# A change to a kernel

A Trainium2 kernel in raw Bass. Each change is traced through the code before it is run; then its result is given, and at the end why.

## The inputs

From the reference program:

~~~python
D_MODEL = 1024
BATCH = 1
SEQ = 256
DEPTH = 2
HEAD_DIM = 64
EPS = 1e-6
A_HEADS = 8
A_PATTERNS = ((128, 1), (512, 4), (2048, 16))
B_Q_HEADS = 8
B_KV_HEADS = 2
B_GROUP = B_Q_HEADS // B_KV_HEADS
B_WINDOW = 128
ATTN_BLOCK = 128
ROPE_THETA = 500000.0
ROT_DIM = HEAD_DIM // 4
C_HEADS = 8
C_KEY_DIM = D_MODEL // C_HEADS
C_VAL_DIM = D_MODEL // C_HEADS
C_CHUNK = 64
D_FF = (7 * D_MODEL) // 2
N_EXPERTS = 8
TOP_K = 2
MOE_BLOCK = 128
N_EVEN = (DEPTH + 1) // 2
N_ODD = DEPTH // 2
A_WIDTH = A_HEADS * HEAD_DIM
B_Q_WIDTH = B_Q_HEADS * HEAD_DIM
B_KV_WIDTH = B_KV_HEADS * HEAD_DIM
IN_ATTN = 3 * A_WIDTH + B_Q_WIDTH + 2 * B_KV_WIDTH
MIX_ATTN = A_WIDTH + B_Q_WIDTH
C_K_WIDTH = C_HEADS * C_KEY_DIM
C_V_WIDTH = C_HEADS * C_VAL_DIM
IN_REC = 2 * C_K_WIDTH + 2 * C_V_WIDTH
kernel_name = "hybrid_dilated_swa_hgrn2_moe"
~~~

The reference program's inputs, by name, type and shape:

~~~text
x: float32 [1, 256, 1024]
positions: int32 [1, 256]
g_mix: float32 [2, 1024]
g_ffn: float32 [2, 1024]
g_final: float32 [1024]
w_in_attn: float32 [1, 1024, 2304]
w_out_attn: float32 [1, 1024, 1024]
attn_sinks: float32 [1, 8]
w_in_rec: float32 [1, 1024, 4096]
rec_lower_bounds: float32 [2, 1024]
rec_norm_g: float32 [1, 1024]
w_out_rec: float32 [1, 1024, 1024]
w_gate_dense: float32 [1, 1024, 3584]
w_up_dense: float32 [1, 1024, 3584]
w_down_dense: float32 [1, 3584, 1024]
w_router: float32 [1, 1024, 8]
w_gate_moe: float32 [1, 8, 1024, 3584]
w_up_moe: float32 [1, 8, 1024, 3584]
w_down_moe: float32 [1, 8, 3584, 1024]
~~~

## The kernel

This version passes the check below. Parts that the changes do not touch are left out, as marked.

~~~python
from contextlib import ExitStack
import numpy as np
import concourse.bass as bass
from concourse import mybir
ALU = mybir.AluOpType
ACT = mybir.ActivationFunctionType
AX = mybir.AxisListType
F32 = mybir.dt.float32
F32R = mybir.dt.float32r
I32 = mybir.dt.int32
U32 = mybir.dt.uint32
U8 = mybir.dt.uint8
P = 128
TT = 2
TOK = P * TT
D = 1024
KC = D // P
# ... lines 18 to 24 left out
FF = 3584
NE = 8
CAP = 128
UNIT = 2048
BLK = 512
RAW = 7
SPL = 3
FB = FF // BLK
FCH = FF // P
FFN_UNITS = 4 * FB + FCH // 2
# ... lines 35 to 39 left out
GATE, UP, TR, YB = 0, 2, 4, 6
TB = (4, 5, 2, 3)
OB = (0, 1, 6, 7)
SB, PB, VB = (0, 1), 2, (4, 5)
QKT = (0, 1, 2, 3, 6, 7, 3)
OUT_A = ((3, 6), (7, 0))
# ... lines 46 to 48 left out
LAST = ((TR, TR + 1), (GATE, UP))
OUT_R = ((0, 1), (2, 3))
class Tally:
    def __init__(self):
        self.count, self.per, self.var = {}, {}, None
    def at(self, key, less=0):
        c = self.count.get(key, 0) - less
        p = self.per.get(key, 0)
        return c if self.var is None or not p else self.var * p + c
    def step(self, key, by=1):
        self.count[key] = self.count.get(key, 0) + by
        return self.at(key)
    def enter(self, var, per):
        self.var, self.per, self.start = var, per, dict(self.count)
# ... lines 63 to 66 left out
        self.count, self.var = dict(self.start), rounds
def spread(ap, dim, n):
    shape = list(ap.shape)
    assert shape[dim] == 1
    shape[dim] = n
    return ap.broadcast_to(shape)
# ... lines 73 to 75 left out
def build(nc, x, positions, g_mix, g_ffn, g_final, w_in_attn, w_out_attn, attn_sinks, w_in_rec,
# ... lines 77 to 79 left out
    with ctx:
        def sb(name, shape, dt=F32):
            return ctx.enter_context(nc.sbuf_tensor(name, shape, dt))
        def sem(name):
            return ctx.enter_context(nc.semaphore(name))
# ... lines 85 to 87 left out
        X = sb("X", [P, TT, D])
        U = sb("U", [P, TT, D])
        t_hi = sb("t_hi", [P, KC, TOK], F32R)
        t_lo = sb("t_lo", [P, KC, TOK], F32R)
        h_hi = sb("h_hi", [P, 2, BLK], F32R)
        h_lo = sb("h_lo", [P, 2, BLK], F32R)
        work = sb("work", [P, 13312])
        ident = sb("ident", [P, P])
        tri = sb("tri", [P, P])
        ones = sb("ones", [P, P])
        slots = sb("slots", [P, P])
        iota8 = sb("iota8", [P, 8])
# ... lines 100 to 106 left out
        ss = sb("ss", [P, 5, 8])
        rs_row = sb("rs_row", [P, TOK])
        ss16 = sb("ss16", [P, 3, TT, CH])
        dg = sb("dg", [P, CH * TT])
        epsc = sb("epsc", [P, 4])
# ... lines 112 to 118 stand in the diff
        rt = sb("rt", [P, 12, TT, 8])
# ... lines 120 to 127 stand in the diff
            return work[:, a:a + n]
        NH = 2 * AH + BH + 2 * KVH + AH
        proj = w_at(0, TT * NH * HD).rearrange("p (t h d) -> p t h d", t=TT, h=NH)
        qkT = w_at(4608, 13 * TOK).rearrange("p (c n) -> p c n", c=13)
        sc = w_at(7936, 3 * 384).rearrange("p (s n) -> p s n", s=3)
        pT = w_at(9088, 2 * 384).rearrange("p (s n) -> p s n", s=2)
        rp = w_at(9856, 4 * TT * 26 * 8).rearrange("p (s t h d) -> p s t h d", s=4, t=TT, h=26)
        mi = w_at(4608, 3 * 384).bitcast(I32).rearrange("p (s n) -> p s n", s=3)
        mf = w_at(4608 + 1152, 5 * 384).rearrange("p (s n) -> p s n", s=5)
        biasA = w_at(11520, 384)
        biasB = w_at(11904, 384)
        rows = work[0:56, 12288:12288 + P]
        qT = w_at(0, 2048)
        kT = w_at(2048, 2048)
        fT = w_at(4096, 2048)
        aT = w_at(8192, 2048)
        aX = w_at(10240, 1024)
        V = w_at(11264, 2048).rearrange("p (t n) -> p t n", t=TT)
        sq = w_at(0, 2048).rearrange("p (s n) -> p s n", s=4)
# ... lines 147 to 156 stand in the diff
        def proj_place(nb, t, src):
            first = (0, AH, 28, 2 * AH, 2 * AH + BH)[nb]
            if nb == 3:
                return (proj[:, t, first:first + 8, :].rearrange("p (j a) d -> p a j d", a=2),
                        src[:].rearrange("p (a j d) -> p a j d", a=2, j=4))
            h = 4 if nb == 4 else 8
            return proj[:, t, first:first + h, :], src[:, 0:h * HD].rearrange("p (h d) -> p h d", h=h)
        x_in, small_in, pos_in = sem("x_in"), sem("small_in"), sem("pos_in")
        row_in, wr_in, gf_in = sem("row_in"), sem("wr_in"), sem("gf_in")
        sinks = sem("sinks")
        loaded = [sem(f"loaded{i}") for i in range(RAW)]
        hi_done, lo_done = sem("hi_done"), sem("lo_done")
        unit_done = sem("unit_done")
        full = [sem(f"full{i}") for i in range(8)]
        free = [sem(f"free{i}") for i in range(8)]
        pool_seq, act_seq, dve_seq = sem("pool_seq"), sem("act_seq"), sem("dve_seq")
        consts = sem("consts")
        sq_done = sem("sq_done")
        rs_done = sem("rs_done")
        u_done = sem("u_done")
        sg_done = sem("sg_done")
        row_done = sem("row_done")
        th_done = sem("th_done")
        rope_r, rope_s = sem("rope_r"), sem("rope_s")
        rope_m = sem("rope_m")
        lb_e = sem("lb_e")
        lb_d = sem("lb_d")
        roped = sem("roped")
        mx_ready, ex_ready = sem("mx_ready"), sem("ex_ready")
        p_ready, pv_done, oh_done = sem("p_ready"), sem("pv_done"), sem("oh_done")
        fg_done = sem("fg_done")
        qk_done = sem("qk_done")
        tot_done = sem("tot_done")
        qp_done = sem("qp_done")
        lev_done = sem("lev_done")
        kr_done = sem("kr_done")
        osq_done, oss_done, ostd_done = sem("osq_done"), sem("oss_done"), sem("ostd_done")
        hh_done = sem("hh_done")
        wr_hi_d, wr_split = sem("wr_hi_d"), sem("wr_split")
# ... lines 196 to 202 stand in the diff
        stream = []
        for nb in range(4):
            stream += col_blocks(wa, nb * BLK, BLK)
        stream += [wa.rearrange("(k p) f -> p k f", p=P)[:, :, 4 * BLK:4 * BLK + 256]]
        out_a = [col_blocks(w_out_attn[0], nb * BLK, BLK) for nb in range(2)]
        stream += [out_a[nb][h] for h in range(2) for nb in range(2)]
        for b in range(FB):
            stream += col_blocks(w_gate_dense[0], b * BLK, BLK) + col_blocks(w_up_dense[0], b * BLK, BLK)
# ... lines 211 to 213 left out
        for first in (D, 0):
            stream += [narrow[:, :, first + 256 * j:first + 256 * j + 256] for j in range(4)]
        for first in (2 * D, 3 * D):
            for nb in range(2):
                stream += col_blocks(wrr, first + nb * BLK, BLK)
        for nb in range(2):
# ... lines 220 to 231 stand in the diff
            n = Tally()
            xv = x[0].rearrange("(t p) d -> p t d", p=P)
            sp.dma_start(X[:, 0, :], xv[:, 0, :]).then_inc(x_in, 16)
            sp.dma_start(rows[0:16, :], g_mix.rearrange("l (k p) -> (l k) p", p=P)).then_inc(small_in, 16)
            sp.dma_start(rows[16:32, :], g_ffn.rearrange("l (k p) -> (l k) p", p=P)).then_inc(small_in, 16)
            sp.dma_start(X[:, 1, :], xv[:, 1, :]).then_inc(x_in, 16)
            sp.dma_start(rows[32:40, :], rec_norm_g.rearrange("l (k p) -> (l k) p", p=P)).then_inc(small_in, 16)
            sp.dma_start(rows[40:56, :], rec_lower_bounds.rearrange("l (k p) -> (l k) p", p=P)).then_inc(small_in, 16)
            def load(src, k):
                seen = n.step("unit")
                if k >= RAW:
                    sp.wait_ge(lo_done, n.at("unit", RAW))
                shape = src.shape
                dst = raw[:, k % RAW, :]
# ... lines 246 to 249 left out
                sp.dma_start(dst, src).then_inc(loaded[k % RAW], 16)
# ... lines 251 to 262 left out
            sp.wait_ge(rounds_in, 1)
            before = sp.value_load(nrounds[0:1, 1:2], min_val=NE - 1, max_val=2 * NE - 1)
# ... lines 265 to 275 left out
            for t in range(TT):
                sp.wait_ge(out_done, t + 1)
                sp.dma_start(ov[:, t, :], outb[:, t, :]).then_inc(stored, 16)
            sp.wait_ge(stored, 16 * TT)
        @block.gpsimd
        def _(pool):
            pool.memset(ident[:], 0.0).then_inc(pool_seq, 1)
# ... lines 283 to 285 left out
            pool.memset(epsc[:, 1:2], float(np.pi / 2)).then_inc(consts, 1)
            pool.wait_ge(pool_seq, 2)
            pool.affine_select(out=ident[:], in_=ident[:], compare_op=ALU.not_equal, fill=1.0, base=0,
                               pattern=[[-1, P]], channel_multiplier=1).then_inc(consts, 1)
            pool.affine_select(out=tri[:], in_=tri[:], compare_op=ALU.is_gt, fill=0.0, base=0,
                               pattern=[[1, P]], channel_multiplier=-1).then_inc(consts, 1)
            pool.iota(slots[:], pattern=[[1, P]], base=1, channel_multiplier=0,
                      allow_small_or_imprecise_dtypes=True).then_inc(consts, 1)
            pool.iota(iota8[:], pattern=[[1, 8]], base=0, channel_multiplier=0,
                      allow_small_or_imprecise_dtypes=True).then_inc(consts, 1)
            pool.iota(mi[:, 0, 0:P], pattern=[[-1, P]], base=0, channel_multiplier=1).then_inc(consts, 1)
            pool.iota(mi[:, 0, P:3 * P], pattern=[[-1, TOK]], base=P, channel_multiplier=1).then_inc(consts, 1)
# ... lines 298 to 303 stand in the diff
                    w = 1024 >> (lev - 1)
                    below = tot[lev - 1][:, hf * w:(hf + 1) * w].rearrange("p (n two) -> p n two", two=2)
                    if lev > 1:
                        pool.wait_ge(tot_done, hf * (LEVELS - 1) + lev - 1)
                    pool.tensor_tensor(tot[lev][:, hf * w // 2:(hf + 1) * w // 2], below[:, :, 0],
                                       below[:, :, 1], ALU.mult).then_inc(tot_done, 1)
            pool.wait_ge(tot_done, 2 * (LEVELS - 1))
            for lev in range(LEVELS):
                for hf in range(2):
                    half = 1 << lev
                    pool.wait_ge(lev_done, 2 * lev + hf + 1)
                    kv = kT[:, hf * 1024:(hf + 1) * 1024].rearrange("p (n two h) -> p n two h", two=2, h=half)
                    tv = tot[lev][:, hf * (1024 >> lev):(hf + 1) * (1024 >> lev)].rearrange(
# ... lines 317 to 322 stand in the diff
            def link(ins):
                ins.then_inc(act_seq, 1)
                act.wait_ge(act_seq, n.step("seq"))
            def wait_full(b):
                n.step(f"fill{b}")
                act.wait_ge(full[b], n.step(f"full{b}"))
            def wait_units(k, *banks):
                saw_product(*banks)
                act.wait_ge(unit_done, unit_at(k))
            def unit_at(k):
                return k if n.var is None else n.var * FFN_UNITS + k
            def saw_product(*banks):
                for b in banks:
                    n.step(f"fill{b}")
            def drained(*banks):
                for b in banks:
                    act.wait_ge(free[b], n.at(f"fill{b}"))
            def saw(*banks):
                for b in banks:
                    n.step(f"fill{b}")
                    n.step(f"full{b}")
            def split_to(k):
                while n.count.get("u", 0) < k:
                    u = n.count["u"] = n.count.get("u", 0) + 1
                    n.step("unit")
                    r = (u - 1) % RAW
                    act.wait_ge(loaded[r], n.step(f"loaded{r}", 16))
                    if u > SPL:
                        act.wait_ge(unit_done, n.at("unit", SPL))
                    act.activation(w_hi[:, (u - 1) % SPL, :], raw[:, r, :], ACT.Copy).then_inc(hi_done, 1)
# ... lines 353 to 486 left out
            for j in range(4):
                split_to(55 + j + 1 + SPL)
                saw_product(j)
                drained(j)
                act.activation(fT[:, j * BLK:(j + 1) * BLK], fT[:, j * BLK:(j + 1) * BLK],
                               ACT.Sigmoid).then_inc(sg_done, 1)
            for j in range(4):
                split_to(59 + j + 1 + SPL)
                saw_product(4 + j)
                drained(4 + j)
                act.activation(qT[:, j * BLK:(j + 1) * BLK], qT[:, j * BLK:(j + 1) * BLK],
                               ACT.Silu).then_inc(sg_done, 1)
            for nb in range(4):
# ... lines 500 to 502 left out
                for t in range(TT):
                    act.activation((V if nb < 2 else U)[:, t, cs], bank[2 * nb % 4 + t][:],
                                   ACT.Copy if nb < 2 else ACT.Silu,
                                   scale=ss[:, 2, 4 + t:5 + t]).then_inc(free[2 * nb % 4 + t], 1)
# ... lines 507 to 523 left out
            next_stage(3, 24, U0, OUT_R[0] + OUT_R[1])
            saw(6)
            act.dma_start(gf[:], g_final.rearrange("(o n) -> o n", o=1).broadcast_to([P, D])).then_inc(gf_in, 16)
            saw(5, 4, 5)
            act.wait_ge(rt_d, 1)
            act.activation(rt[:, 5, :, 0:1], rt[:, 4, :, 0:1], ACT.Exp).then_inc(rt_e, 1)
            def gather_hi():
                for m, b in enumerate((GATE + 1, UP + 1)):
                    wait_full(b)
                    for c in range(4):
# ... lines 534 to 559 stand in the diff
                gather_hi()
                for g in range(2, 7):
# ... lines 562 to 569 stand in the diff
            for t in range(TT):
                saw(*LAST[t])
                drained(*LAST[t])
                link(act.activation(U[:, t, :], X[:, t, :], ACT.Square, accum_out=ss[:, 4, t:t + 1]))
                act.activation(ss[:, 4, 2 + t:3 + t], ss[:, 4, t:t + 1], ACT.Sqrt, scale=1.0 / D,
                               bias=epsc[:, 0:1]).then_inc(sq_done, 1)
        @block.vector
        def _(dve):
            n = Tally()
            def link(ins):
                ins.then_inc(dve_seq, 1)
                dve.wait_ge(dve_seq, n.step("seq"))
            def wait_full(b):
                n.step(f"fill{b}")
                dve.wait_ge(full[b], n.step(f"full{b}"))
            def wait_units(k, *banks):
                saw_product(*banks)
                dve.wait_ge(unit_done, unit_at(k))
            def unit_at(k):
                return k if n.var is None else n.var * FFN_UNITS + k
            def saw_product(*banks):
                for b in banks:
                    n.step(f"fill{b}")
            def drained(*banks):
                for b in banks:
                    dve.wait_ge(free[b], n.at(f"fill{b}"))
            def saw(*banks):
                for b in banks:
                    n.step(f"fill{b}")
                    n.step(f"full{b}")
            def split_to(k):
                while n.count.get("u", 0) < k:
                    u = n.count["u"] = n.count.get("u", 0) + 1
                    dve.wait_ge(hi_done, n.step("unit"))
                    s, r = (u - 1) % SPL, (u - 1) % RAW
                    dve.tensor_tensor(w_lo[:, s, :], raw[:, r, :], w_hi[:, s, :].bitcast(F32),
                                      ALU.subtract).then_inc(lo_done, 1)
# ... lines 607 to 610 left out
            def t_lo_part(gain, first=None):
                for j in range(4):
# ... lines 613 to 615 left out
                    dve.wait_ge(th_done, n.step("th", 2))
# ... lines 617 to 796 left out
            def add_to_x(t, nb, b):
                xb = X[:, t, nb * BLK:(nb + 1) * BLK]
# ... lines 799 to 816 left out
            for b in range(FB):
# ... lines 818 to 828 left out
                wait_units(base + 4 * b + 4, UP, UP + 1)
# ... lines 830 to 836 left out
            wait_units(base + FFN_UNITS, *ybank)
# ... lines 838 to 847 left out
            dve.tensor_copy(rs_row[:], bank[7][:, 0:TOK]).then_inc(free[7], 1)
            drained(7)
            def scale_rows(to, base, j, b):
                wait_units(base + j + 1, b)
                dve.tensor_tensor(to[:, j * BLK:(j + 1) * BLK].rearrange("p (c n) -> p c n", c=2),
                                  bank[b][:].rearrange("p (c n) -> p c n", c=2),
                                  spread(rs_row[:].rearrange("p (c n) -> p c n", c=1), 1, 2),
                                  ALU.mult).then_inc(free[b], 1)
            for j in range(4):
# ... lines 857 to 859 left out
                for c in range(2):
                    hd = 2 * j + c
                    fc = fT[:, hd * TOK:(hd + 1) * TOK]
                    link(dve.tensor_scalar(fc, fc, lbc[:, 6, hd:hd + 1], lbc[:, 5, hd:hd + 1], ALU.mult, ALU.add))
                    dve.tensor_scalar(kT[:, hd * TOK:(hd + 1) * TOK], fc, -1.0, 1.0, ALU.mult,
                                      ALU.add).then_inc(fg_done, 1)
            for j in range(4):
                split_to(59 + j + 1 + SPL)
# ... lines 868 to 873 stand in the diff
                dve.tensor_tensor(qT[:, js], qT[:, js], fT[:, js], ALU.mult).then_inc(qp_done, 1)
            def own():
                wait_full(4)
                dve.tensor_copy(dg[:], bank[4][:, 0:CH * TT]).then_inc(free[4], 1)
                drained(4)
                link(dve.tensor_tensor(aT[:].rearrange("p (n c) -> p n c", c=P),
                                       spread(ident[:].rearrange("p (o c) -> p o c", o=1), 1, CH * TT),
                                       spread(dg[:].rearrange("p (n o) -> p n o", o=1), 2, P), ALU.mult))
            def level(i, hf):
                lb = level_bank(i, hf)
                saw_product(lb)
                dve.wait_ge(lev_done, 2 * i + hf + 1)
                if i == LEVELS:
                    dve.tensor_copy(aX[:, hf * BLK:(hf + 1) * BLK], bank[lb][:]).then_inc(free[lb], 1)
# ... lines 888 to 894 left out
                at = aT[:, hf * 1024:(hf + 1) * 1024].rearrange("p (a n two h) -> p a n two h", a=8, two=2, h=half)
                mk = lev_mask[:, i, :].rearrange("p (a n two h) -> p a n two h", a=1, two=2, h=half)
                pb = bank[lb][:].rearrange("p (a n h) -> p a n h", a=8, h=half)
                if i:
                    drained(level_bank(i - 1, hf))
                dve.copy_predicated(at[:, :, :, 1, :], spread(mk[:, :, :, 1, :], 1, 8), pb).then_inc(free[lb], 1)
# ... lines 901 to 914 left out
            def o_sums(f4):
# ... lines 916 to 918 left out
                dve.reduce_sum(ss16[:, 0, t, 4 * hf:4 * hf + 4],
                               sq[:, f4, :].rearrange("p (h v) -> p h v", h=4), AX.X).then_inc(oss_done, 1)
            def o_scaled(f4):
# ... lines 922 to 930 left out
                ins.then_inc(free[OB[f4]], 1)
# ... lines 932 to 940 left out
            dve.tensor_copy(lgT[:], bank[6][0:2 * NE, 0:TOK]).then_inc(free[6], 1)
            inverse_rms(3)
            R = [rt[:, i] for i in range(12)]
            wait_full(5)
            dve.tensor_copy(R[0], bank[5][:, 0:16].rearrange("p (t e) -> p t e", t=TT)).then_inc(free[5], 1)
            drained(5)
            for t in range(TT):
                dve.max(R[1][:, t, :], R[0][:, t, :]).then_inc(dve_seq, 1)
            n.step("seq", 2)
            dve.wait_ge(dve_seq, n.at("seq"))
            for t in range(TT):
                dve.max_index(rti[:, t, :], R[1][:, t, :], R[0][:, t, :]).then_inc(dve_seq, 1)
            n.step("seq", 2)
            dve.wait_ge(dve_seq, n.at("seq"))
            link(dve.tensor_copy(R[2], rti[:]))
            for t in range(TT):
                for r in range(2):
                    dve.tensor_scalar(R[6 + r][:, t, :], iota8[:], R[2][:, t, r:r + 1], None,
                                      ALU.is_equal).then_inc(dve_seq, 1)
            n.step("seq", 4)
            dve.wait_ge(dve_seq, n.at("seq"))
            dve.tensor_tensor(R[8], R[6], R[7], ALU.add).then_inc(mask_done, 1)
# ... lines 963 to 965 left out
            for t in range(TT):
                dve.tensor_scalar(U[:, t, :], X[:, t, :], ss[:, 3, 4 + t:5 + t], None, ALU.mult).then_inc(u_done, 1)
# ... lines 968 to 970 left out
            dve.scalar_tensor_tensor(cols[:, :, 0:NE], pos, 1.0, R[8], ALU.add, ALU.mult).then_inc(free[4], 1)
            drained(4)
            for t in range(TT):
                dve.tensor_scalar(S[:, t, :], slots[:], cols[:, t, 0:1], None, ALU.is_equal).then_inc(s_done, 1)
            n.step("s", 2)
            wait_full(5)
            dve.reduce_max(cnt[:, 0:1], bank[5][:, 16:24], AX.X).then_inc(free[5], 1)
# ... lines 978 to 987 stand in the diff
            dve.wait_ge(rt_e, 1)
            link(dve.tensor_scalar(R[4][:, :, 1:2], R[5][:, :, 0:1], 1.0, None, ALU.add))
            link(dve.reciprocal(R[4][:, :, 2:3], R[4][:, :, 1:2]))
            link(dve.tensor_tensor(R[4][:, :, 3:4], R[5][:, :, 0:1], R[4][:, :, 2:3], ALU.mult))
            for t in range(TT):
                link(dve.tensor_scalar(R[9][:, t, :], R[6][:, t, :], R[4][:, t, 2:3], None, ALU.mult))
# ... lines 994 to 1004 stand in the diff
                    dve.wait_ge(th_done, n.step("th", 4))
                    for c in range(4):
                        k = 4 * m + c
                        ins = dve.scalar_tensor_tensor(
# ... lines 1009 to 1032 stand in the diff
                        for g in range(2):
                            hidden_lo(g)
                    split_to(U0 + 4 * b + 7)
# ... lines 1036 to 1057 stand in the diff
            for t in range(TT):
                drained(*LAST[t])
                dve.wait_ge(sq_done, 5 + t)
                link(dve.reciprocal(ss[:, 4, 4 + t:5 + t], ss[:, 4, 2 + t:3 + t]))
                dve.scalar_tensor_tensor(outb[:, t, :], X[:, t, :], ss[:, 4, 4 + t:5 + t], gf[:], ALU.mult,
                                         ALU.mult).then_inc(out_done, 1)
        @block.tensor
        def _(pe):
            n = Tally()
            def open_bank(b):
                last = n.at(f"fill{b}")
                n.step(f"fill{b}")
                if not (isinstance(last, int) and last == 0):
                    pe.wait_ge(free[b], last)
            def drained(*banks):
                for b in banks:
                    pe.wait_ge(free[b], n.at(f"fill{b}"))
            def unit():
                s = n.count.get("u", 0) % SPL
                n.count["u"] = n.count.get("u", 0) + 1
                pe.wait_ge(lo_done, n.step("unit"))
# ... lines 1079 to 1083 left out
            def transposes(rows_of, halves=((), ())):
                for j in range(4):
                    if j % 2 == 0:
                        drained(*halves[j // 2])
                    open_bank(TB[j])
                    for c in range(2):
                        for t in range(TT):
                            k = 2 * j + c
                            last = pe.transpose(bank[TB[j]][:, c * TOK + t * P:c * TOK + (t + 1) * P],
                                                rows_of[:, t, k * P:(k + 1) * P], ident[:])
                    last.then_inc(full[TB[j]], 1)
            def cols_block(banks, tiles, n_cols=BLK, units=2, fresh=()):
                for b in banks:
                    open_bank(b)
                for h in range(units):
                    if fresh:
                        drained(*fresh[h * len(fresh) // 2:(h + 1) * len(fresh) // 2])
                    col_unit(banks, tiles, h, units, n_cols)
            def col_unit(banks, tiles, h, units, n_cols=BLK):
                s = unit()
                for t in range(tiles):
                    last = col_half(banks, t, h, units, s, n_cols)
                last.then_inc(unit_done, 1)
            def col_half(banks, t, h, units, s, n_cols=BLK, mixed=False):
                per = KC // units
                for k in range(per):
# ... lines 1110 to 1114 left out
                    last = triple(bank[banks[t]][:, 0:n_cols], a_hi[:, t * P:(t + 1) * P],
# ... lines 1116 to 1124 left out
            def qk_transposes(j):
                open_bank(QKT[j])
                for c in range(min(2, 13 - 2 * j)):
                    for t in range(TT):
                        hp = 2 * (2 * j + c)
                        last = pe.transpose(bank[QKT[j]][:, c * TOK + t * P:c * TOK + (t + 1) * P],
# ... lines 1131 to 1141 left out
            def filler(s):
# ... lines 1143 to 1145 left out
                if u in (6, 7):
                    if u == 6:
                        open_bank(6 + t)
                    last = col_half([6, 7], t, u - 6, 2, slot[0])
                elif u == 8:
                    if t == 0:
                        open_bank(3)
                    for k in range(KC):
                        ws = slice(k * 256, (k + 1) * 256)
                        last = triple(bank[3][:, t * 256:(t + 1) * 256], t_hi[:, k, t * P:(t + 1) * P],
                                      t_lo[:, k, t * P:(t + 1) * P], w_hi[:, slot[0], ws], w_lo[:, slot[0], ws],
                                      k == 0, k == KC - 1)
                else:
# ... lines 1159 to 1161 left out
                    last = col_half(OUT_A[u - 9], t, 0, 2, slot[0], mixed=True)
# ... lines 1163 to 1180 left out
            for s in range(AH + BH + 3):
# ... lines 1182 to 1196 left out
                if 0 <= s - 2 < AH + BH:
# ... lines 1198 to 1200 left out
                    for m in range(3):
                        last = pe.transpose(bank[PB][:, m * P:(m + 1) * P], sc[:, h % 3, m * P:(m + 1) * P],
# ... lines 1203 to 1215 left out
            def hidden_transposes(g, tiles):
                open_bank(TR + g % 2)
                per = 4 // tiles
                for c in range(per):
                    for t in range(tiles):
                        f0 = (g * per + c) * P
                        last = pe.transpose(bank[TR + g % 2][:, (c * tiles + t) * P:(c * tiles + t + 1) * P],
                                            H[:, t, f0:f0 + P], ident[:])
                last.then_inc(full[TR + g % 2], 1)
            def down_units(g, tiles, ybanks, groups):
                drained(TR + g % 2)
                per = 4 // tiles
                for u in range(per // 2):
                    s = unit()
                    for c in range(2):
                        cc = u * 2 + c
                        for t in range(tiles):
                            for m in range(2):
# ... lines 1234 to 1236 left out
                                last = triple(bank[ybanks[2 * t + m]][:], h_hi[:, g % 2, hs], h_lo[:, g % 2, hs],
# ... lines 1238 to 1256 left out
            for first in (0, 4):
                for j in range(4):
# ... lines 1259 to 1264 left out
                    for c in range(2):
                        for k in range(KC):
# ... lines 1267 to 1269 left out
                            last = triple(bank[first + j][:, c * TOK:(c + 1) * TOK], w_hi[:, s, ws], w_lo[:, s, ws],
                                          t_hi[:, k, :], t_lo[:, k, :], k == 0, k == KC - 1)
                    last.then_inc(unit_done, 1)
            def level(i, hf):
# ... lines 1274 to 1278 left out
                if i == LEVELS:
                    for c in range(4):
                        at = (4 * hf + c) * TOK
                        last = pe.matmul(bank[lb][:, c * P:(c + 1) * P], kT[:, at:at + P], qT[:, at + P:at + TOK],
                                         start=True, stop=True)
                else:
                    half = 1 << i
                    for c in range(8):
                        at = hf * 1024 + c * P
                        qv = qT[:, at:at + P].rearrange("p (n two h) -> p n two h", two=2, h=half)
                        last = pe.matmul(bank[lb][:, c * P // 2:(c + 1) * P // 2].rearrange("p (n h) -> p n h", h=half),
                                         kT[:, at:at + P], qv[:, :, 1, :], start=True, stop=True)
                last.then_inc(lev_done, 1)
            def own_products():
                pe.wait_ge(qk_done, 4)
                open_bank(4)
                for c in range(CH * TT):
                    last = pe.matmul(bank[4][:, c:c + 1], aT[:, c * P:(c + 1) * P], ones[:, 0:1],
                                     start=True, stop=True)
                last.then_inc(full[4], 1)
            for nb in range(4):
# ... lines 1300 to 1302 left out
                for h in range(2):
# ... lines 1304 to 1309 left out
                    col_half([ba, ba + 1], 1, h, 2, s).then_inc(unit_done, 1)
# ... lines 1311 to 1315 left out
            for t in range(TT):
                drained(*(level_bank(LEVELS - 1 + t, hf) for hf in range(2)))
                for hf in range(2):
                    b = OB[2 * t + hf]
                    open_bank(b)
                    for c in range(4):
# ... lines 1322 to 1326 left out
                        last = pe.matmul(o, aT[:, hd * TOK + t * P:hd * TOK + (t + 1) * P], V[:, t, vs],
                                         start=t == 0, stop=True)
                    last.then_inc(full[b], 1)
# ... lines 1330 to 1335 left out
            for k in range(KC):
                if k % 4 == 0:
                    drained(TB[k // 2], TB[k // 2 + 1])
                for part in (t_hi, t_lo):
                    last = pe.matmul(bank[6][0:2 * NE, 0:TOK], wr16[:, k, :], part[:, k, :],
                                     start=k == 0 and part is t_hi, stop=k == KC - 1 and part is t_lo)
            last.then_inc(full[6], 1)
            drained(6)
            open_bank(5)
            for t in range(TT):
                last = pe.matmul(bank[5][:, t * NE:(t + 1) * NE], lgT[:, t * P:(t + 1) * P], fold[:],
                                 start=True, stop=True)
            last.then_inc(full[5], 1)
            open_bank(4)
            pe.wait_ge(mask_done, 1)
            m0, m1 = rt[:, 8, 0, :], rt[:, 8, 1, :]
            pe.matmul(bank[4][:, 0:8], tri[:], m0, start=True, stop=True)
            pe.matmul(bank[4][:, 8:16], tri[:], m1, start=True, stop=False)
            pe.matmul(bank[4][:, 8:16], ones[:], m0, start=False, stop=True).then_inc(full[4], 1)
            open_bank(5)
# ... lines 1356 to 1364 stand in the diff
                        k = 4 * m + c
                        for t in range(TT):
# ... lines 1367 to 1399 stand in the diff
                    down_units(g, 1, (YB, YB + 1), 7)
                    if g + 2 < 7:
                        if g + 2 == 6:
                            drained(UP)
                        hidden_transposes(g + 2, 1)
                n.count["u"] = U0
                n.leave(nr)
            drained(YB, YB + 1)
            for t in range(TT):
                scatter(t, LAST[t])
# ... lines 1410 to 1428 left out
~~~

## The check

Each version is built for the chip and then run in the instruction-level simulator with its race detector on. The run must end, and the outputs must be finite and agree with the reference within bounds. A version can fail by a data race, a semaphore race, a deadlock, NaN or inf, wrong values, a read of memory that it has not written, or a refusal by the build. The simulator fills memory that was never written with NaN and refuses most reads of bytes that still belong to an earlier tile. The race detector takes semaphore waits and drains, with what follows from them, as order. Queue order serves between TensorE's matmuls and transposes, except in the row-tile case below; on another engine it does not order a compute instruction's write after an earlier compute instruction's read, whatever the distance. It also counts as data races, when nothing orders them, two engines on one PSUM bank and 32-partition quadrant, reads included; two matmuls from different row tiles of one tiling mode into one bank and quadrant; and two Pool instructions in which different Q7 cores both read or both write the same 16 partitions, the cores being counted from each operand's start partition. A wait on an engine's compute instruction covers its earlier compute instructions. Most reads of SBUF or PSUM bytes last written under another tensor's name are refused, padding included.

## Change 1, to the kernel above

~~~diff
--- before.py
+++ after.py
@@ -112,7 +112,7 @@
         wr = sb("wr", [P, KC, NE])
         wr16 = sb("wr16", [P, KC, 2 * NE], F32R)
         wr_hi, wr_lo = wr16[:, :, 0:NE], wr16[:, :, NE:2 * NE]
-        ST = sb("ST", [P, TOK], F32R)
+        ST = sb("ST", [P, TOK])
         lgT = sb("lgT", [2 * NE, TOK])
         fold = sb("fold", [2 * NE, NE])
         att = sb("att", [P, 3, 16])
@@ -120,8 +120,13 @@
         rti = sb("rti", [P, TT, 8], U32)
         cols = sb("cols", [P, TT, 2 * NE + 1])
         gates = sb("gates", [P, TT, 2 * NE])
-        cur = sb("cur", [P, 4])
-        cnt = sb("cnt", [P, 2])
+        gl = sb("gl", [P, TT])
+        ebase = sb("ebase", [P, 8])
+        rowf = sb("rowf", [P, 4, TT, 8])
+        row_f = sb("row_f", [P, 4, TT, 2])
+        row_to = sb("row_to", [P, TT, 2], U32)
+        row_from = sb("row_from", [P, TT, 2], U32)
+        cnt = sb("cnt", [P, 4])
         nrounds = sb("nrounds", [P, 2], I32)
         bank = [ctx.enter_context(nc.psum_tensor(f"bank{i}", [P, BLK], F32)) for i in range(8)]
         def w_at(a, n):
@@ -147,10 +152,15 @@
         tot = [fT] + [w_at(6144 + 2048 - (4096 >> i), 2048 >> i) for i in range(1, LEVELS)]
         xr, xr2 = w_at(12416, P), w_at(12544, P)
         H = w_at(0, TT * FF).rearrange("p (t f) -> p t f", t=TT)
-        y_hi = [t_hi[:, 4 * m:4 * m + 4, CAP:2 * CAP] for m in range(2)]
-        y_lo = [t_lo[:, 4 * m:4 * m + 4, CAP:2 * CAP] for m in range(2)]
+        xrow = w_at(3584, D)
+        ybuf = w_at(4608, D)
         S = w_at(8704, TOK).rearrange("p (t c) -> p t c", t=TT)
+        SL = w_at(8960, TOK).rearrange("p (t c) -> p t c", t=TT)
         gf = w_at(9216, D)
+        back = [[w_at(5632, D), w_at(6656, D)], [w_at(10240, D), w_at(11264, D)]]
+        zeros = w_at(9216, D)
+        sent = nc.dram_tensor("sent", [(2 * NE + 1) * CAP, D], F32).ap()
+        done = nc.dram_tensor("done", [2 * NE * CAP, D], F32).ap()
         outb = w_at(0, TT * D).rearrange("p (t n) -> p t n", t=TT)
         def outputs_at(t_part, h_part, j):
             return t_part[:, j, :] if j >= AH // 2 else h_part[:, j // 2, j % 2 * TOK:(j % 2 + 1) * TOK]
@@ -196,7 +206,10 @@
         rt_d, rt_e = sem("rt_d"), sem("rt_e")
         mask_done, rounds_in = sem("mask_done"), sem("rounds_in")
         s_done = sem("s_done")
-        yh_done = sem("yh_done")
+        last_done = sem("last_done")
+        zero_set, zeroed, shares_set = sem("zero_set"), sem("zeroed"), sem("shares_set")
+        rows_set, rows_sent, row_block = sem("rows_set"), sem("rows_sent"), sem("row_block")
+        y_stored, y_back = sem("y_stored"), sem("y_back")
         out_done, stored = sem("out_done"), sem("stored")
         wa = w_in_attn[0]
         wrr = w_in_rec[0]
@@ -220,12 +233,13 @@
             stream += col_blocks(w_out_rec[0], nb * BLK, BLK)
         U0 = len(stream)
         assert FFN_UNITS % RAW == 0 and FFN_UNITS % SPL == 0
-        FILLS = {GATE: 4, GATE + 1: 3 + 1, UP: 4, UP + 1: 3 + 1, TR: 2 + 1 + 4, TR + 1: 2 + 3, YB: 1, YB + 1: 1}
-        FULLS = {GATE + 1: 1, UP + 1: 1, TR: 7, TR + 1: 5}
+        FILLS = {GATE: 4, GATE + 1: 3 + 1, UP: 4, UP + 1: 3 + 1, TR: 4, TR + 1: 3, YB: 1, YB + 1: 1}
+        FULLS = {GATE + 1: 1, UP + 1: 1, TR: 4, TR + 1: 3}
         ROUND = dict([(f"fill{b}", c) for b, c in FILLS.items()] + [(f"full{b}", c) for b, c in FULLS.items()],
                      unit=FFN_UNITS)
         def level_bank(i, hf):
             return 4 + (1 + 2 * i + hf) % 4
+        Y_FREED = (5, 5)
         block = ctx.enter_context(nc.Block())
         @block.sync
         def _(sp):
@@ -298,6 +312,13 @@
             pool.iota(mi[:, 1, 0:P], pattern=[[0, P]], base=0, channel_multiplier=1).then_inc(consts, 1)
             pool.iota(mi[:, 1, P:2 * P], pattern=[[1, P]], base=0, channel_multiplier=0).then_inc(consts, 1)
             pool.iota(mi[:, 1, 2 * P:3 * P], pattern=[[1, P]], base=0, channel_multiplier=-1).then_inc(consts, 1)
+            pool.wait_ge(unit_done, 20)
+            pool.memset(zeros, 0.0).then_inc(zero_set, 1)
+            pool.wait_ge(zero_set, 1)
+            for r in range(1, 2 * NE):
+                pool.dma_start(sent[r * CAP:(r + 1) * CAP, :], zeros).then_inc(zeroed, 16)
+            pool.wait_ge(zeroed, 16 * (2 * NE - 1))
+            pool.dma_start(sent[2 * NE * CAP:, :], zeros).then_inc(y_stored, 16)
             for hf in range(2):
                 pool.wait_ge(fg_done, 4 * (hf + 1))
                 for lev in range(1, LEVELS):
@@ -317,6 +338,34 @@
                         "p (n two o) -> p n two o", two=2, o=1)
                     pool.tensor_tensor(kv[:, :, 0, :], kv[:, :, 0, :], spread(tv[:, :, 1, :], 2, half),
                                        ALU.mult).then_inc(kr_done, 1)
+            pool.wait_ge(rows_set, 1)
+            pool.wait_ge(u_done, TT)
+            pool.wait_ge(y_stored, 16)
+            for t in range(TT):
+                for r in range(2):
+                    pool.indirect_dma_start(out=sent, out_offset=bass.IndirectOffsetOnAxis(ap=row_to[:, t, r:r + 1], axis=0),
+                                            in_=U[:, t, :], in_offset=None).then_inc(rows_sent, 16)
+            pool.wait_ge(rows_sent, 16 * 2 * TT)
+            pool.wait_ge(rounds_in, 1)
+            before = pool.value_load(nrounds[0:1, 1:2], min_val=NE - 1, max_val=2 * NE - 1)
+            sent_v = sent.rearrange("(r p) d -> p r d", p=CAP)
+            done_v = done.rearrange("(r p) d -> p r d", p=CAP)
+            with pool.Fori(0, before) as i:
+                pool.wait_ge(unit_done, i * FFN_UNITS + (U0 + 4 * FB + 1 - FFN_UNITS))
+                pool.dma_start(xrow, sent_v[:, bass.ds(i + 1, 1), :]).then_inc(row_block, 16)
+                pool.wait_ge(free[YB], i + Y_FREED[0] + 1)
+                pool.wait_ge(free[YB + 1], i + Y_FREED[1] + 1)
+                pool.dma_start(done_v[:, bass.ds(i, 1), :], ybuf).then_inc(y_stored, 16)
+            pool.wait_ge(unit_done, before * FFN_UNITS + (U0 + 4 * FB + 1 - FFN_UNITS))
+            pool.dma_start(xrow, sent_v[:, bass.ds(before + 1, 1), :]).then_inc(row_block, 16)
+            pool.wait_ge(y_stored, before * 16 + 16)
+            pool.tensor_tensor(row_f[:, 3], row_f[:, 1], rt[:, 4, :, 2:4], ALU.mult).then_inc(shares_set, 1)
+            pool.wait_ge(shares_set, 1)
+            for t in range(TT):
+                for r in range(2):
+                    pool.indirect_dma_start(out=back[t][r], out_offset=None, in_=done,
+                                            in_offset=bass.IndirectOffsetOnAxis(ap=row_from[:, t, r:r + 1], axis=0)
+                                            ).then_inc(y_back, 16)
         @block.scalar
         def _(act):
             n = Tally()
@@ -534,26 +583,20 @@
                         k = 4 * m + c
                         act.activation(t_hi[:, k, 0:CAP], bank[b][:, c * P:(c + 1) * P], ACT.Copy,
                                        scale=col[:, 24 + k:25 + k]).then_inc(th_done, 1)
-            def y_copy():
-                for m in range(2):
-                    act.activation(y_hi[m], bank[YB + m][:].rearrange("p (c n) -> p c n", c=4), ACT.Copy).then_inc(yh_done, 1)
+            wait_full(TR)
             gather_hi()
+            act.activation(ST[:], bank[TR][:, 0:TOK], ACT.Copy).then_inc(free[TR], 1)
             act.wait_ge(rounds_in, 1)
+            print("FILLS",n.count["fill6"],n.count["fill7"])
             nr = act.value_load(nrounds[0:1, 0:1], min_val=NE, max_val=2 * NE)
             with act.Fori(0, nr) as i:
-                n.enter(i, dict(ROUND, **{f"loaded{r}": 16 * FFN_UNITS // RAW for r in range(RAW)}))
+                n.enter(i, dict(ROUND, **{f"loaded{r}": 16 * FFN_UNITS // RAW for r in range(RAW)}, stored=16))
                 for b in range(FB):
-                    if b == 3:
-                        split_to(U0 + 4 * b + 3)
-                        wait_full(TR)
-                        act.activation(ST[:], bank[TR][:, 0:TOK], ACT.Copy).then_inc(free[TR], 1)
                     split_to(U0 + 4 * b + 5)
                     wait_units(U0 + 4 * b + 2, GATE + b % 2)
                     act.activation(H[:, 0, b * BLK:(b + 1) * BLK], bank[GATE + b % 2][:],
                                    ACT.Silu).then_inc(free[GATE + b % 2], 1)
                     saw_product(UP + b % 2)
-                    if b < 2:
-                        saw(TR, TR + 1)
                 for g in range(2):
                     hidden_hi(g)
                 split_to(U0 + 28 + SPL)
@@ -562,8 +605,9 @@
                     split_to(U0 + 28 + 2 * (g - 2) + 2 + SPL)
                     hidden_hi(g)
                 split_to(U0 + FFN_UNITS + AHEAD)
+                act.wait_ge(y_stored, n.step("stored", 16))
                 wait_units(U0 + FFN_UNITS, YB, YB + 1)
-                y_copy()
+                act.activation(ybuf[:, 0:BLK], bank[YB][:], ACT.Copy).then_inc(free[YB], 1)
                 n.count["u"] = U0 + AHEAD
                 n.leave(nr)
             act.activation(epsc[:, 2:3], epsc[:, 0:1], ACT.Sqrt)
@@ -868,6 +912,9 @@
                 scale_rows(qT, 59, j, 4 + j)
                 dve.wait_ge(sg_done, 4 + j + 1)
                 js = slice(j * BLK, (j + 1) * BLK)
+                if j == 0:
+                    dve.wait_ge(zeroed, 16 * (2 * NE - 1))
+                    dve.wait_ge(y_stored, 16)
                 dve.tensor_tensor(aT[:, js], qT[:, js], kT[:, js], ALU.mult).then_inc(qk_done, 1)
                 dve.wait_ge(qk_done, j + 1)
                 dve.wait_ge(fg_done, 2 * (j + 1))
@@ -978,10 +1025,8 @@
             drained(5)
             link(dve.tensor_scalar(cnt[:, 1:2], cnt[:, 0:1], float(CAP), float(NE), ALU.is_gt, ALU.mult))
             link(dve.tensor_scalar(nrounds[:, 0:1], cnt[:, 1:2], float(NE), None, ALU.add))
-            link(dve.tensor_scalar(nrounds[:, 1:2], cnt[:, 1:2], float(NE - 1), None, ALU.add))
-            dve.memset(cur[:, 2:4], 0.0).then_inc(dve_seq, 1)
-            n.step("seq")
-            dve.tensor_scalar(ST[:], rs_row[:], 0.0, None, ALU.mult).then_inc(rounds_in, 1)
+            dve.tensor_scalar(nrounds[:, 1:2], cnt[:, 1:2], float(NE - 1), None, ALU.add).then_inc(rounds_in, 1)
+            dve.wait_ge(rounds_in, 1)
             dve.tensor_scalar(cols[:, :, NE:2 * NE], cols[:, :, 0:NE], -float(CAP), None, ALU.add).then_inc(dve_seq, 1)
             dve.memset(cols[:, :, 2 * NE:2 * NE + 1], 0.0).then_inc(dve_seq, 1)
             n.step("seq", 2)
@@ -994,11 +1039,19 @@
                 link(dve.scalar_tensor_tensor(gates[:, t, 0:NE], R[7][:, t, :], R[4][:, t, 3:4], R[9][:, t, :],
                                               ALU.mult, ALU.add))
             link(dve.tensor_copy(gates[:, :, NE:2 * NE], gates[:, :, 0:NE]))
-            def round_slots(i):
-                link(dve.tensor_copy(cur[:, 0:2].rearrange("p (t o) -> p t o", o=1), cols[:, :, bass.ds(i, 1)]))
-                for t in range(TT):
-                    dve.tensor_scalar(S[:, t, :], slots[:], cur[:, t:t + 1], None, ALU.is_equal).then_inc(s_done, 1)
-                n.step("s", 2)
+            link(dve.tensor_scalar(ebase[:], iota8[:], float(CAP), -1.0, ALU.mult, ALU.add))
+            link(dve.tensor_scalar(rowf[:, 0], cols[:, :, 0:NE], CAP + 0.5, float((NE - 1) * CAP), ALU.is_gt, ALU.mult))
+            link(dve.tensor_tensor(rowf[:, 1], cols[:, :, 0:NE], rowf[:, 0], ALU.add))
+            link(dve.tensor_tensor(rowf[:, 1], rowf[:, 1],
+                                   spread(ebase[:].rearrange("p (o e) -> p o e", o=1), 1, TT), ALU.add))
+            for r in range(2):
+                link(dve.tensor_tensor(rowf[:, 2 + r], rowf[:, 1], R[6 + r], ALU.mult))
+                link(dve.reduce_sum(row_f[:, 0, :, r], rowf[:, 2 + r], AX.X))
+            dve.tensor_copy(row_to[:], row_f[:, 0]).then_inc(rows_set, 1)
+            link(dve.tensor_scalar(cnt[:, 2:3], cnt[:, 1:2], float(CAP), float((NE - 1) * CAP) - 0.5, ALU.mult, ALU.add))
+            link(dve.tensor_scalar(row_f[:, 1], row_f[:, 0], cnt[:, 2:3], None, ALU.is_lt))
+            link(dve.tensor_tensor(row_f[:, 2], row_f[:, 0], row_f[:, 1], ALU.mult))
+            link(dve.tensor_copy(row_from[:], row_f[:, 2]))
             def gather_lo():
                 for m, b in enumerate((GATE + 1, UP + 1)):
                     wait_full(b)
@@ -1009,24 +1062,22 @@
                             t_lo[:, k, 0:CAP], bank[b][:, c * P:(c + 1) * P], col[:, 24 + k:25 + k],
                             t_hi[:, k, 0:CAP].bitcast(F32), ALU.mult, ALU.subtract)
                     ins.then_inc(free[b], 1)
-            def y_lo_part():
-                saw_product(YB, YB + 1)
-                for m in range(2):
-                    dve.wait_ge(yh_done, n.step("yh"))
-                    dve.tensor_tensor(y_lo[m], bank[YB + m][:].rearrange("p (c n) -> p c n", c=4),
-                                      y_hi[m].bitcast(F32),
-                                      ALU.subtract).then_inc(free[YB + m], 1)
             def scatter_add(t, banks):
                 for m, b in enumerate(banks):
                     wait_full(b)
                     xb = X[:, t, m * BLK:(m + 1) * BLK]
-                    dve.scalar_tensor_tensor(xb, bank[b][:], cur[:, 2 + t:3 + t], xb, ALU.mult,
+                    dve.scalar_tensor_tensor(xb, bank[b][:], gl[:, t:t + 1], xb, ALU.mult,
                                              ALU.add).then_inc(free[b], 1)
+            nr = dve.value_load(nrounds[0:1, 0:1], min_val=NE, max_val=2 * NE)
+            link(dve.tensor_copy(gl[:].rearrange("p (t o) -> p t o", o=1), cols[:, :, bass.ds(nr - 1, 1)]))
+            for t in range(TT):
+                dve.tensor_scalar(SL[:, t, :], slots[:], gl[:, t:t + 1], None, ALU.is_equal).then_inc(last_done, 1)
+            dve.wait_ge(last_done, TT)
+            link(dve.tensor_copy(gl[:].rearrange("p (t o) -> p t o", o=1), gates[:, :, bass.ds(nr - 1, 1)]))
+            saw(TR)
             gather_lo()
-            dve.wait_ge(rounds_in, 1)
-            nr = dve.value_load(nrounds[0:1, 0:1], min_val=NE, max_val=2 * NE)
             with dve.Fori(0, nr) as i:
-                n.enter(i, dict(ROUND, seq=2, s=2, th=8, hh=7, yh=2))
+                n.enter(i, dict(ROUND, th=8, hh=7, stored=16))
                 for b in range(FB):
                     if b == FB - 1:
                         split_to(U0 + 4 * b + 5)
@@ -1036,22 +1087,23 @@
                     saw_product(GATE + b % 2)
                     wait_units(U0 + 4 * b + 4, UP + b % 2)
                     h_block(b, 0, UP + b % 2, GATE + b % 2)
-                    if b < 2:
-                        scatter_add(b, LAST[0])
-                    if b == 3:
-                        saw(TR)
-                        dve.wait_ge(full[TR], n.at(f"full{TR}"))
-                        round_slots(i + 1)
-                        link(dve.tensor_copy(cur[:, 2:4].rearrange("p (t o) -> p t o", o=1),
-                                             gates[:, :, bass.ds(i, 1)]))
                 gather_lo()
                 for g in range(2, 7):
                     split_to(U0 + 28 + 2 * (g - 2) + 2 + SPL)
                     hidden_lo(g)
                 split_to(U0 + FFN_UNITS + AHEAD)
-                y_lo_part()
+                dve.wait_ge(y_stored, n.step("stored", 16))
+                wait_units(U0 + FFN_UNITS, YB, YB + 1)
+                dve.tensor_copy(ybuf[:, BLK:D], bank[YB + 1][:]).then_inc(free[YB + 1], 1)
                 n.count["u"] = U0 + AHEAD
                 n.leave(nr)
+            dve.wait_ge(y_back, 16 * 2 * TT)
+            for r in range(2):
+                for t in range(TT):
+                    dve.scalar_tensor_tensor(X[:, t, :], back[t][r], row_f[:, 3, t, r:r + 1], X[:, t, :], ALU.mult,
+                                             ALU.add).then_inc(dve_seq, 1)
+                n.step("seq", 2)
+                dve.wait_ge(dve_seq, n.at("seq"))
             for t in range(TT):
                 scatter_add(t, LAST[t])
             dve.wait_ge(gf_in, 16)
@@ -1356,9 +1408,8 @@
             pe.matmul(bank[5][:, 16:24], ones[:], m0, start=True, stop=False)
             pe.matmul(bank[5][:, 16:24], ones[:], m1, start=False, stop=True).then_inc(full[5], 1)
             def gather():
-                pe.wait_ge(s_done, n.step("s", 2))
-                if n.var is None:
-                    pe.wait_ge(u_done, TT)
+                pe.wait_ge(s_done, 2)
+                pe.wait_ge(u_done, TT)
                 for m, b in enumerate((GATE + 1, UP + 1)):
                     open_bank(b)
                     for c in range(4):
@@ -1367,33 +1418,36 @@
                             last = pe.matmul(bank[b][:, c * P:(c + 1) * P], U[:, t, k * P:(k + 1) * P],
                                              S[:, t, :], start=t == 0, stop=t == TT - 1)
                     last.then_inc(full[b], 1)
+            def row_transposes():
+                pe.wait_ge(row_block, n.step("row", 16))
+                for m, b in enumerate((GATE + 1, UP + 1)):
+                    open_bank(b)
+                    for c in range(4):
+                        k = 4 * m + c
+                        last = pe.transpose(bank[b][:, c * P:(c + 1) * P], xrow[:, k * P:(k + 1) * P], ident[:])
+                    last.then_inc(full[b], 1)
             def scatter(t, banks):
                 for m, b in enumerate(banks):
                     open_bank(b)
-                    o = bank[b][:].rearrange("p (c n) -> p c n", c=4)
-                    pe.matmul(o, ST[:, t * P:(t + 1) * P], y_hi[m], start=True, stop=False)
-                    pe.matmul(o, ST[:, t * P:(t + 1) * P], y_lo[m], start=False, stop=True).then_inc(full[b], 1)
+                    pe.matmul(bank[b][:], ST[:, t * P:(t + 1) * P], ybuf[:, m * BLK:(m + 1) * BLK],
+                              start=True, stop=True).then_inc(full[b], 1)
             gather()
+            pe.wait_ge(last_done, TT)
+            open_bank(TR)
+            for t in range(TT):
+                last = pe.transpose(bank[TR][:, t * P:(t + 1) * P], SL[:, t, :], ident[:])
+            last.then_inc(full[TR], 1)
             pe.wait_ge(rounds_in, 1)
             nr = pe.value_load(nrounds[0:1, 0:1], min_val=NE, max_val=2 * NE)
             with pe.Fori(0, nr) as i:
-                n.enter(i, {k: c for k, c in dict(ROUND, s=2).items() if k[:4] != "full"})
+                n.enter(i, {k: c for k, c in dict(ROUND, row=16).items() if k[:4] != "full"})
                 for b in range(FB):
                     cols_block([GATE + b % 2], 1, fresh=(GATE + 1, UP + 1) if b == 0 else ())
                     cols_block([UP + b % 2], 1)
-                    if b < 2:
-                        if b == 0:
-                            drained(YB, YB + 1)
-                        scatter(b, LAST[0])
-                    if b == 2:
-                        open_bank(TR)
-                        for t in range(TT):
-                            last = pe.transpose(bank[TR][:, t * P:(t + 1) * P], S[:, t, :], ident[:])
-                        last.then_inc(full[TR], 1)
                     if b == FB - 2:
                         for g in range(2):
                             hidden_transposes(g, 1)
-                gather()
+                row_transposes()
                 open_bank(YB)
                 open_bank(YB + 1)
                 for g in range(7):
~~~

### Trace

**Step 1. The diff in order.**
- `ST` becomes F32. `cur` goes; `gl`, `ebase`, `rowf`, `row_f`, `row_to`, `row_from` arrive, and `cnt` grows to 4.
- Work views: `xrow` 3584–4607, `ybuf` 4608–5631, `SL` 8960–9215, `back` 5632–7679 and 10240–12287, `zeros` 9216–10239. DRAM gets `sent` (2176 rows) and `done` (2048 rows).
- New semaphores: `last_done`, `zero_set`, `zeroed`, `shares_set`, `rows_set`, `rows_sent`, `row_block`, `y_stored`, `y_back`.
- `FILLS`/`FULLS` for TR and TR+1 change. `Y_FREED = (5, 5)` is new.
- Pool: zero fill, row scatter, a round loop that loads `xrow` and stores `ybuf`, and final gathers.
- ScalarE: `ST` is made once before the loop; `ybuf` first half is copied from bank 6; a `print` of `fill6`, `fill7` appears.
- VectorE: waits before `aT`, row arithmetic, `SL`, `ybuf` second half, and a final sum from `back`.
- TensorE: `row_transposes` replaces the in-loop gather, and scatter happens only at the end.

**Step 2. Zero fill.** `pool.wait_ge(unit_done, 20)` lies in the dense FFN, since attention ends at unit 8+1+4 = 13. `zeros` covers columns of `pT` and `rp`, whose readers come before those units; H ends at 7168. The next tenant is `aT` (8192–10239), whose j = 0 write waits for `zeroed` 240 and `y_stored` 16. Both fill groups are covered at full counts.

**Step 3. Row numbers.** A token with rank c in expert e gets c − 1 + 128e, plus 896 when c > 128. For c = 129 and e = 0 this is 1024, the first row of block 8. `rowf[:, 1]` is masked by `R[6 + r]` and summed, so one value remains. The threshold is 895.5 for 8 rounds and 8·128 + 895.5 = 1919.5 for 16, which separates exactly the last round. `rt[:, 4, :, 2:4]` holds the two shares, matching R[6] and R[7]. The values hold.

**Step 4. Blocks of `sent`.** Round 0 uses the on-chip gather. Pool loads blocks 1 to `before`, then `before + 1`, so `row_block` reaches 16·nr, as nr calls to `row_transposes` need. Block 16 is zeroed under `y_stored`, waited for at 16. The scatter waits for `u_done` and `rows_set`, and the loads wait for all 64 counts of `rows_sent`.

**Step 5. Reuse of `xrow`.** U0 is 55 + 8 + 8 + 4 = 75. FFN_UNITS is 28 + 14 = 42. At i = 1 pool waits for 42 + 75 + 29 − 42 = 104, one down unit into round 0, issued after round 0's `row_transposes`. Matmuls complete in program order by the Trainium skill's TensorE page, so `xrow` has been read. At i = 0 the bound is 62, and `rows_set` stands well past the recurrent layer.

**Step 6. TR counts.** Hidden groups 0, 2, 4, 6 give bank TR four fills, and 1, 3, 5 give TR+1 three, matching the constants. Before the loop PE fills TR once; ScalarE uses `wait_full(TR)` and frees it; VectorE uses `saw(TR)`. VectorE posts `last_done` before `gather_lo`, so PE's wait for it after `gather` closes no cycle.

**Step 7. Does the store of `ybuf` wait for `ybuf`?** Pool has
`pool.wait_ge(free[YB], i + Y_FREED[0] + 1)` and the same for YB+1. At i = 0 both ask for 6. The writers are ScalarE's copy with `.then_inc(free[YB], 1)` and VectorE's with `.then_inc(free[YB + 1], 1)`, one increment a round. So the constant 5 must equal the frees of each bank before the loop.

Frees of bank 6 before the loop:
- `QKT` names 6 once; filler opens 6 once; `OUT_A` names 6 once.
- Recurrent projection with `first` = 4 fills 4 to 7 once each, freed in `scale_rows(qT, 59, j, 4 + j)`.
- Levels: `4 + (1 + 2*i + hf) % 4` visits every bank of 4–7 once per two levels. With half = 1<<i up to 64 in a 128 tile and i == LEVELS the cross-tile case, there are eight levels, so four fills each.
- `OB` names 6 once; `lgT` frees 6 once.

That gives at least 9, even leaving the `OUT_A` entry aside, whose opening line is left out. Bank 7 has `QKT`, filler, `rs_row`, projection, four levels and `OB`: again at least 9. The omitted lines could only add fills, because a semaphore count does not go down here.

**Step 8. Consequence by hand.** When pool passes `rounds_in`, the `lgT` copy has freed bank 6, so `free[6]` is at least 9 and `free[7]` too. The demand of 6 at i = 0 is already met; so are 7, 8 and 9 at i = 1 to 3. After issuing the first `xrow` load pool therefore issues `pool.dma_start(done_v[...0...], ybuf)` at once, before round 0 has produced any Y.

Could another wait order this DMA with round 0's writes? On pool's side only `unit_done` ≥ 62 stands before it. On the writers' side, round 0 asks for `y_stored` ≥ 16, met by the zero DMA of block 16. The first `ybuf` store raises it only to 32, which nobody waits for before round 0's copies. The DMA read of 4608–5631 and both engine writes are thus unordered. `row_block` counts the xrow load, not the store, and a DMA issued later on the same queue is not ordered by it.

**Step 9. Would another failure come first?** The bytes of `ybuf` were written earlier under the name `work`, so the premature read is not of unwritten memory. Stores of round 0 data would also be stale, giving wrong sums. Later `y_stored` increments can overlap too, since pool runs ahead of the waits for 32; this comes after round 0. No wait lacks an increment, so a hang is not suggested. The DMA operands are `[P, D]` against `[P, 1, D]`; the printed lines do not decide how the builder treats the unit axis.

**Step 10. The tail.** `y_stored` at `before*16 + 16` covers all stores before gathering. Row_f[:, 1] and the shares are written before VectorE's loop; with the broken free wait, the order of row_f[:, 1] before pool's `tensor_tensor` rests on later round progress through `unit_done`, which does require VectorE's work in the loop. `back` at 5632 is clear of `ybuf`.

**Step 11. Weighing.** The row arithmetic, block counts and TR counts hold. The fault is `Y_FREED = (5, 5)`, well under the real number of frees, so the store of `ybuf` is not ordered after its writers on any schedule. The expected first report is a data race on `ybuf` in round 0, with stale rows in `done` behind it. A build refusal over the unit axis is the smaller alternative.

Verdict before the run: it fails with a data race (chance of passing: 5 in 100).

### Result

The version failed with a data race.

~~~text
RaceCondition: Single-core race (core 0)
WRITE(work) without proper synchronization with prior op READ(work) that updates y_stored to 48, but this WRITE only waited on y_stored >= 16. The prior op is SDMA packets on SWDGE queue 0 (qPoolDynamic) engines 0,1,2,3,4,5,6,7,8,9,10,11,12,13,14,15 (#23 on engine 0).
Prior Instruction I-826 :  PL DMACopy out=[dt.float32@done_set:R[Pool_tmp_824][[1024, 128], [1, 1024]], R64[Pool_bcreg1_lo:Pool_bcreg1_hi]] in=[dt.float32@work_set+4608:[[13312, 128], [1, 1024]], R64[Pool_bcreg1_lo:Pool_bcreg1_hi]] queue=qPoolDynamic mode=Copy oob_is_err=True cce_op=AluOpType.bypass single_packet=False ant_dge_precooked=False  update:S[y_stored]+=16
Current Instruction I-1759 : ACT Activation wait:S[unit_done]>=R[Activation_tmp_1756] out=[dt.float32@work_set+4608:[[13312, 128], [1, 512]]] in=[dt.float32@bank6_set:[[512, 128], [1, 512]], 0, 1, 0] func=ActivationFunctionType.Copy  update:S[free6]++1
~~~

## Trying a fix

Steps 7 and 8 found this: I-826 is Pool's store of `ybuf` (`work+4608`), released by stale `Y_FREED`, and I-1759 is ScalarE's round-0 copy, waiting only for `y_stored` 16. A dedicated count of finished `ybuf` halves avoids the bank counts that left-out lines hide.

~~~diff
--- before.py
+++ after.py
@@ -211,4 +211,5 @@
         rows_set, rows_sent, row_block = sem("rows_set"), sem("rows_sent"), sem("row_block")
         y_stored, y_back = sem("y_stored"), sem("y_back")
+        y_set = sem("y_set")
         out_done, stored = sem("out_done"), sem("stored")
         wa = w_in_attn[0]
@@ -240,5 +241,4 @@
         def level_bank(i, hf):
             return 4 + (1 + 2 * i + hf) % 4
-        Y_FREED = (5, 5)
         block = ctx.enter_context(nc.Block())
         @block.sync
@@ -354,6 +354,5 @@
                 pool.wait_ge(unit_done, i * FFN_UNITS + (U0 + 4 * FB + 1 - FFN_UNITS))
                 pool.dma_start(xrow, sent_v[:, bass.ds(i + 1, 1), :]).then_inc(row_block, 16)
-                pool.wait_ge(free[YB], i + Y_FREED[0] + 1)
-                pool.wait_ge(free[YB + 1], i + Y_FREED[1] + 1)
+                pool.wait_ge(y_set, i * 2 + 2)
                 pool.dma_start(done_v[:, bass.ds(i, 1), :], ybuf).then_inc(y_stored, 16)
             pool.wait_ge(unit_done, before * FFN_UNITS + (U0 + 4 * FB + 1 - FFN_UNITS))
@@ -608,5 +607,6 @@
                 act.wait_ge(y_stored, n.step("stored", 16))
                 wait_units(U0 + FFN_UNITS, YB, YB + 1)
-                act.activation(ybuf[:, 0:BLK], bank[YB][:], ACT.Copy).then_inc(free[YB], 1)
+                act.activation(ybuf[:, 0:256], bank[YB][:, 0:256], ACT.Copy).then_inc(free[YB], 1)
+                act.activation(ybuf[:, 256:BLK], bank[YB][:, 256:BLK], ACT.Copy).then_inc(y_set, 1)
                 n.count["u"] = U0 + AHEAD
                 n.leave(nr)
@@ -1095,5 +1095,6 @@
                 dve.wait_ge(y_stored, n.step("stored", 16))
                 wait_units(U0 + FFN_UNITS, YB, YB + 1)
-                dve.tensor_copy(ybuf[:, BLK:D], bank[YB + 1][:]).then_inc(free[YB + 1], 1)
+                dve.tensor_copy(ybuf[:, BLK:BLK + 256], bank[YB + 1][:, 0:256]).then_inc(free[YB + 1], 1)
+                dve.tensor_copy(ybuf[:, BLK + 256:D], bank[YB + 1][:, 256:BLK]).then_inc(y_set, 1)
                 n.count["u"] = U0 + AHEAD
                 n.leave(nr)
@@ -1449,4 +1450,5 @@
                             hidden_transposes(g, 1)
                 row_transposes()
+                pe.wait_ge(y_set, i * 2)
                 open_bank(YB)
                 open_bank(YB + 1)
@@ -1460,4 +1462,5 @@
                 n.leave(nr)
             drained(YB, YB + 1)
+            pe.wait_ge(y_set, nr * 2)
             for t in range(TT):
                 scatter(t, LAST[t])
~~~

Two increments of `y_set` a round, each on an engine's last piece, order Pool's store after all of `ybuf`. TensorE's added waits for `2i` and `2nr` keep both banks and the final scatter behind the second pieces, while the old bank counts stay unchanged. The main risk is a second fault in the row traffic or the tail that this early race hid; the new counts close no cycle, so passing is more likely than not. Chance of passing: 68 in 100.

The patched version passed the check.

The pass confirms that counting finished halves on `y_set` cures the race; it was not run on a chip. The patch gives up the single copy per engine, adding one instruction on ScalarE and one on VectorE each round. No run shows whether TensorE's `i * 2` wait is needed: Pool's wait for the previous round already precedes the `xrow` load behind `row_block`. The leftover `print` still stands.

## Why change 1 failed

A threshold on a cumulative semaphore must exceed the count that the semaphore can reach without the event that it is to catch. The rule comes from the code: each fill of a bank ends in one free, and Pool's constant of 5 left out at least four of the earlier frees of each bank. The report belongs to store i = 1; of the waits before it only `unit_done` ≥ 104 reaches into round 0, and that count comes before round 0's copies.

Before the change `ybuf` did not exist, and Y stayed in `y_hi` and `y_lo`, which no DMA read; `yh_done` and the bank frees ordered the engines.

A chip would be harmed: the store may read `ybuf` before the copy, leaving wrong rows in `done`. The Trainium skill's DMA page gives semaphore completion as the order an author has.

The trace in hindsight. Steps 7 and 8 decided it, by the true cause. Step 7's "at least 9" is a lower bound, and it is enough. Step 8 is false in "only `unit_done` ≥ 62 stands before it": pool had also waited for `rows_sent` 64, `rounds_in` 1 and `free[YB]` ≥ 6, none of which orders the copies. The step followed store i = 0, while the message names store i = 1 against round 0's copy. Step 9 is false where it says that the overlap of later `y_stored` increments comes after round 0: store i = 1, which raises the count to 48, can be issued from `unit_done` 104, before round 0's copy, which waits for 117. Step 9's stale rows were not seen in a run. Its unit-axis doubt is settled, since the store was built and simulated. The trace did not ask who writes the blocks of `done` that 8 rounds leave unwritten. By the masks none is gathered: `row_from` stays below 896, inside blocks 0 to 6, and the patched version passed without zeroing the rest.

To carry over. When a change waits on a cumulative semaphore, such as a bank's frees, with a hand-written offset, recount every earlier increment; an offset that is too low lets the wait pass before the event that it is to catch.
